# A change to a kernel

A Trainium2 kernel in Tile. Each change is traced through the code before it is run; then its result is given, and at the end why.

## The inputs

From the reference program:

~~~python
D_MODEL = 2048
BATCH = 1
SEQ = 256
DEPTH = 1
DEC_BATCH = 8
DEC_SEQ = 8
PAST_LEN = 2048
PAGE_SIZE = 128
W_A = D_MODEL // 4
N_HEADS_A = 4
CONV_K = 31
W_B = D_MODEL // 4
N_HEADS_B = 4
HEAD_B = W_B // N_HEADS_B
CHUNK = 128
W_C = D_MODEL // 2
SSM_GROUP = 16
N_GROUPS_C = W_C // SSM_GROUP
SSM_STATE = 64
W_MIX = W_A + W_B + W_C
D_IN = 2 * W_A + 2 * W_B + W_C
D_FF = -(-(8 * D_MODEL) // (3 * 256)) * 256
EPS = 1e-6
LOG_DT_MIN = -6.907755
LOG_DT_MAX = -2.302585
kernel_name = "hymba_conv_gmlp_s5_decode_step"
_first_inputs = setup_inputs
_narrow_inputs = setup_inputs
~~~

The reference program's inputs, by name, type and shape:

~~~text
x_prompt: float32 [1, 256, 2048]
x_sample: float32 [8, 8, 2048]
state_conv: float32 [1, 8, 30, 512]
state_ssm_re: float32 [1, 8, 64, 64]
state_ssm_im: float32 [1, 8, 64, 64]
g_mix: float32 [1, 2048]
w_in: float32 [1, 2048, 3072]
conv_w: float32 [1, 31, 512]
conv_b: float32 [1, 512]
ln_a_g: float32 [1, 512]
ln_a_b: float32 [1, 512]
ln_v_g: float32 [1, 512]
ln_v_b: float32 [1, 512]
w_s: float32 [1, 4, 128, 128]
b_s: float32 [1, 4, 128]
a_re: float32 [1, 64, 64]
a_im: float32 [1, 64, 64]
log_dt: float32 [1, 64]
b_re: float32 [1, 64, 64, 16]
b_im: float32 [1, 64, 64, 16]
c_re: float32 [1, 64, 16, 64]
c_im: float32 [1, 64, 16, 64]
d_skip: float32 [1, 64, 16]
w_glu: float32 [1, 64, 16, 32]
b_glu: float32 [1, 64, 32]
w_out: float32 [1, 2048, 2048]
g_ffn: float32 [1, 2048]
w_gu: float32 [1, 2048, 11264]
w_down: float32 [1, 5632, 2048]
g_final: float32 [2048]
~~~

## The kernel

This version passes the check below. Parts that the changes do not touch are left out, as marked.

~~~python
import math
from contextlib import ExitStack
import concourse.bass as bass
import concourse.tile as tile
from concourse import mybir
from concourse.masks import make_identity
F32 = mybir.dt.float32
F32R = mybir.dt.float32r
I32 = mybir.dt.int32
AF = mybir.ActivationFunctionType
ALU = mybir.AluOpType
PSUM = bass.MemoryType.PSUM
NT = 320
NP = 256
KC = 16
EPS = 1e-6
MAGIC = 12582912.0
MULT, ADD, SUB = ALU.mult, ALU.add, ALU.subtract
FF_BLOCKS = [(0, 16), (16, 32), (32, 44)]
SQH = math.sqrt(0.5)
GAP = 3
ORDER = "C0 C1 C2 K0 C3 C4 C5 C6 K1 C7 A2 U0 U1 K2 A3 V K3 U2 U3".split()
ZS, ZW, Z4 = 288, 596, 592
def build(nc, tc, I, O):
    with ExitStack() as ctx:
        ctx.enter_context(tc.manual_schedule())
        _build(ctx, nc, tc, I, O)
class Vec:
    def __init__(self, v):
        self.v, self.t = v, 0.0
    def _add(self, out, fixed, per):
        n = 1
        for d in out.shape[1:]:
            n *= d
        self.t += fixed + per * n
    def tensor_tensor(self, out, a, b, op):
        self._add(out, 0.068, 0.00104)
        return self.v.tensor_tensor(out, a, b, op=op)
    def scalar_tensor_tensor(self, out, a, s, b, op0, op1):
        self._add(out, 0.129, 0.00104)
        return self.v.scalar_tensor_tensor(out, a, s, b, op0=op0, op1=op1)
    def tensor_scalar(self, out, a, s1, s2, op0, op1=None):
        self._add(out, 0.129, 0.0006)
        if op1 is None:
            return self.v.tensor_scalar(out, a, s1, s2, op0=op0)
        return self.v.tensor_scalar(out, a, s1, s2, op0=op0, op1=op1)
    def tensor_copy(self, out, a):
        self._add(out, 0.068, 0.00104)
        return self.v.tensor_copy(out, a)
# ... lines 50 to 58 left out
class Later:
    def __init__(self, v):
        self.v, self.ops = v, []
    def __getattr__(self, name):
        return lambda *a, **k: self.ops.append(lambda: getattr(self.v, name)(*a, **k))
class Wait:
    def __init__(self, n):
        self.n = n
# ... lines 67 to 69 left out
class Side:
    def __init__(self, vec):
        self.vec, self.live, self.now, self.pe = vec, [], 0, 0.0
# ... lines 73 to 75 left out
        self.live.sort(key=lambda x: x.prio)
# ... lines 77 to 87 left out
    def run(self):
# ... lines 89 to 93 left out
        while self.vec.t <= self.pe:
# ... lines 95 to 105 left out
    def until(self, cond):
        while not cond():
# ... lines 108 to 113 left out
def _build(ctx, nc, tc, I, O):
    A, G, T = nc.scalar, nc.gpsimd, nc.tensor
    V = Vec(nc.vector)
    side = Side(V)
    wp = ctx.enter_context(tc.tile_pool(name="w", bufs=3))
    ap4 = ctx.enter_context(tc.tile_pool(name="a4", bufs=12))
    kp = ctx.enter_context(tc.tile_pool(name="k", bufs=1))
    dp = ctx.enter_context(tc.tile_pool(name="d", bufs=2, space=bass.MemoryType.DRAM))
    pacc = ctx.enter_context(tc.tile_pool(name="pacc", bufs=3, space=PSUM))
    psm = ctx.enter_context(tc.tile_pool(name="psm", bufs=2, space=PSUM))
    psc = ctx.enter_context(tc.tile_pool(name="psc", bufs=3, space=PSUM))
    mixers = ExitStack()
    mp = mixers.enter_context(tc.tile_pool(name="mix", bufs=1))
# ... lines 127 to 132 left out
    def a4(dt, name):
        return ap4.tile([128, 4, NT], dt, tag="a4", name=name)
    def tmp(tag, shape=(128, NT), dt=F32, bufs=1):
        return mp.tile(list(shape), dt, tag=tag, name=tag, bufs=bufs)
    units = []
    S = {}
    def unit(src, n, mm, cost, pre=None, post=None, whole=False, early=None):
        units.append(dict(src=src, n=n, mm=mm, cost=cost, pre=pre, post=post, whole=whole, early=early))
    def halves(u, n):
        return (slice(0, n // 2), slice(n // 2, n)) if u < 5 else (slice(0, n),)
    def load(u):
        if u < len(units):
            d = units[u]
            d["raw"] = wp.tile([128, d["n"]], F32, tag="raw", name="raw")
            for o in halves(2 * u, d["n"]):
                nc.sync.dma_start(d["raw"][:, o], d["src"][:, o])
    def split_hi(u):
        if u < len(units):
            d = units[u]
            d["hi"] = wp.tile([128, d["n"]], F32 if d["whole"] else F32R, tag="hi", name="hi")
            for o in halves(u, d["n"]):
                A.activation(d["hi"][:, o], d["raw"][:, o], AF.Copy)
    def split_lo(u):
        if u < len(units) and not units[u]["whole"]:
            d = units[u]
            d["lo"] = wp.tile([128, d["n"]], F32R, tag="lo", name="lo", bufs=2)
            for o in halves(u, d["n"]):
                V.tensor_tensor(d["lo"][:, o], d["raw"][:, o], d["hi"][:, o].bitcast(F32), op=SUB)
    class Box:
        ps = None
    def tile_units(src, rows, post, need=None, psum=acc):
        n = src.shape[1] // 128
        box = Box()
        def make(u, m):
# ... lines 167 to 171 left out
            def mm(hi, lo, a, b):
                r = rows()
                ps = box.ps[:, :NT]
                for j in range(a, b):
                    c = slice(j * 128, j * 128 + 128)
# ... lines 177 to 182 left out
        for u in range(0, n, 8):
            m = min(8, n - u)
            pre, mm = make(u, m)
            out.append((src[:, u * 128:(u + m) * 128], m * 128, mm, m * 0.44, pre,
                        (lambda: post(box.ps[:, :NT])) if u + m == n else None))
# ... lines 188 to 191 left out
    zero = tmp("g1")[:, 0:128]
    nc.vector.memset(zero, 0.0)
    wps = psm.tile([128, 512], F32, tag="sm", name="wps")
    for _ in range(11):
        T.matmul(wps[:, 0:128], zero, zero, start=True, stop=True)
    gcols = kp.tile([128, 3, KC], F32, name="gcols")
    nc.scalar.dma_start(gcols, I["gcols"])
# ... lines 199 to 201 left out
    A.activation(warm, epst, AF.Copy)
    xs = [a4(F32, "x") for _ in range(4)]
    def x_load(q, j, n):
        nc.sync.dma_start(xs[q][:, j:j + n, :], I["xT"][:, 4 * q + j:4 * q + j + n, :])
    prm = tmp("t2", (128, 256))[:, 0:96].rearrange("p (a b) -> p a b", a=3)
    nc.gpsimd.dma_start(prm, I["s5p"])
    cv = tmp("cv", (128, 4, 3))
    bgl = tmp("bgl", (128, 8, 2))
    dsk = tmp("dsk", (128, 8))
# ... lines 211 to 214 left out
    def samples(row):
        return row[:, ZS:ZS + 304].rearrange("p (s t) -> p s t", s=8)
    ones128 = kp.tile([128, 128], F32, name="ones128")
    G.memset(ones128, 1.0 / 128)
    ident = kp.tile([128, 128], F32, name="ident")
    make_identity(nc, ident)
    bds = []
    zrows = [dp.tile([128, ZW], F32, tag="zr", name="zr", bufs=4) for _ in range(4)]
    for i in range(2):
        b_ = tmp(f"bd{i}", (128, 2, 4, 5, 2, 16))
        G.memset(b_, 0.0)
# ... lines 226 to 233 stand in the diff
        big = "is" if shape[1] == NT else "ic"
        r0 = pool.tile(shape, F32, tag=big + "0", name=big + "0")
        A.activation(r0, var, AF.Abs_reciprocal_sqrt, bias=epst[:, 0:1], scale=1.0 / n)
        t = pool.tile(shape, F32, tag=big + "1", name=big + "1")
        A.activation(t, r0, AF.Square, scale=SQH / math.sqrt(n))
        if not neg:
            A.activation(r0, r0, AF.Copy, scale=-1.0)
# ... lines 241 to 244 left out
        V.scalar_tensor_tensor(r, t, 1.5, r0, op0=SUB, op1=MULT)
        yield None
        return r
    E = Later(V)
    cnt = [0]
    ppb = tmp("wv", (128, 1536))
    def pt(shape=(128, 32)):
        n = 1
        for d in shape[1:]:
            n *= d
        o = cnt[0]
        cnt[0] += n
        assert cnt[0] <= 1344
        v = ppb[:, o:o + n]
        return v if len(shape) == 2 else v.rearrange("p (a b) -> p a b", a=shape[1])
    def round_(out, x):
        E.tensor_scalar(out, x, MAGIC, None, op0=ADD)
        E.tensor_scalar(out, out, MAGIC, None, op0=SUB)
    def stt(out, a, s, b, op0, op1):
        E.scalar_tensor_tensor(out, a, s, b, op0=op0, op1=op1)
    def exp_(x):
        xc, n, r, p = pt(), pt(), pt(), pt()
        E.tensor_scalar(xc, x, -87.0, 88.0, op0=ALU.max, op1=ALU.min)
        E.tensor_scalar(n, xc, 1.4426950408889634, None, op0=MULT)
# ... lines 269 to 272 left out
        E.tensor_scalar(p, r, cs[0], None, op0=MULT)
        for c in cs[1:]:
            stt(p, p, c, r, ADD, MULT)
        E.tensor_scalar(n, n, 127.0, 8388608.0, op0=ADD, op1=MULT)
        ni = pt().bitcast(I32)
        E.tensor_copy(ni, n)
        out = pt()
# ... lines 280 to 283 left out
    da, th = pt(), pt()
    E.tensor_tensor(da, dt, ar, op=MULT)
    E.tensor_tensor(th, dt, ai, op=MULT)
    mag = exp_(da)
    mk, k5 = pt((128, 2, 32)), pt((128, 2, 32))
    E.tensor_scalar(k5[:, 0, :], th, 1.0 / math.pi, None, op0=MULT)
    E.tensor_scalar(k5[:, 1, :], th, 1.0 / math.pi, 0.5, op0=MULT, op1=SUB)
# ... lines 291 to 293 left out
    rr, r2, sp = pt((128, 2, 32)), pt((128, 2, 32)), pt((128, 2, 32))
# ... lines 295 to 297 left out
    thb = th[:, None, :].to_broadcast([128, 2, 32])
# ... lines 299 to 301 left out
    E.tensor_tensor(r2, rr, rr, op=MULT)
    cs = [(-1) ** (k // 2) / math.factorial(k) for k in range(15, 1, -2)]
    E.tensor_scalar(sp, r2, cs[0], None, op0=MULT)
# ... lines 305 to 307 left out
    hf, fr = pt((128, 2, 32)), pt((128, 2, 32))
    E.tensor_scalar(hf, k5, 0.5, None, op0=MULT)
    round_(fr, hf)
    E.tensor_tensor(fr, hf, fr, op=SUB)
    E.tensor_tensor(fr, fr, fr, op=MULT)
    E.tensor_scalar(fr[:, 0, :], fr[:, 0, :], -8.0, 1.0, op0=MULT, op1=ADD)
    E.tensor_scalar(fr[:, 1, :], fr[:, 1, :], 8.0, 1.0, op0=MULT, op1=SUB)
    E.tensor_tensor(sp, sp, fr, op=MULT)
    pw = tmp("pw", (128, 2, 5, 32))
    G.memset(pw[:, 0, 0, :], 1.0)
    G.memset(pw[:, 1, 0, :], 0.0)
# ... lines 319 to 349 stand in the diff
        V.tensor_tensor(d2, ai, ai, op=MULT)
        V.tensor_tensor(den, den, d2, op=ADD)
        V.reciprocal(rd, den)
        V.tensor_tensor(d2, den, rd, op=MULT)
        V.tensor_scalar(d2, d2, -1.0, 2.0, op0=MULT, op1=ADD)
        V.tensor_tensor(rd, rd, d2, op=MULT)
    def k_params():
        abi = pw[:, 1, 1, :]
        E.tensor_scalar(pr, pw[:, 0, 1, :], 1.0, None, op0=SUB)
        E.tensor_tensor(u1, pr, ar, op=MULT)
        E.tensor_tensor(u2, abi, ai, op=MULT)
        E.tensor_tensor(u1, u1, u2, op=ADD)
        E.tensor_tensor(kk[:, 0, :], u1, rd, op=MULT)
        E.tensor_tensor(u1, abi, ar, op=MULT)
# ... lines 364 to 377 stand in the diff
    hrows = [(xh[k // 4][:, k % 4, :], xl[k // 4][:, k % 4, :]) for k in range(KC)]
    def x_split(q, a=0, b=4):
        for j in range(a, b):
            g = gcols[:, 0, 4 * q + j:4 * q + j + 1]
            A.activation(xh[q][:, j, :], xs[q][:, j, :], AF.Copy, scale=g)
            V.scalar_tensor_tensor(xl[q][:, j, :], xs[q][:, j, :], g, xh[q][:, j, :].bitcast(F32), op0=MULT, op1=SUB)
    def norm_task():
        b, c = tmp("H", (128, 2, 4, NT)), tmp("U", (128, 2, 4, NT))
# ... lines 386 to 390 left out
        V.tensor_tensor(s, s, sq[1], op=ADD)
        yield Wait(3)
        V.tensor_tensor(sq[2], sq[2], sq[3], op=ADD)
        yield Wait(3)
        V.tensor_tensor(s, s, sq[2], op=ADD)
# ... lines 396 to 400 left out
        S["m"] = [a4(F32, "m") for _ in range(4)]
# ... lines 402 to 404 left out
        T.matmul(pv[:, :NT], ones128, ssq, start=True, stop=True)
        yield None
        S["rstd"] = yield from inv_sqrt(mp, pv[:, :NT], [128, NT], "rs", False, 16.0)
        pc = sm()
        for b_, o in enumerate((0, 128, 192)):
            T.matmul(pc[:, b_:b_ + 1], ssq[:, o:o + 128], ones128[:, 0:1], start=True, stop=True)
# ... lines 411 to 414 left out
    def post_gate(h):
        def f(ps):
            side.until(lambda: "rstd" in S)
            gs = S["gs", h] = tmp("gs", bufs=2)
            V.tensor_tensor(gs, ps, S["rstd"], op=MULT)
            A.activation(gs, gs, AF.Tanh, scale=0.5)
        return f
    def post_val(h):
        def f(ps):
            row, gs, r = S["row", h], S["gs", h], S["rstd"]
            V.scalar_tensor_tensor(gs, gs, 1.0, ps, op0=ADD, op1=MULT)
            V.scalar_tensor_tensor(row[:, 30:286], gs[:, 0:NP], 0.5, r[:, 0:NP], op0=MULT, op1=MULT)
            V.scalar_tensor_tensor(samples(row)[:, :, 30:38], gs[:, NP:].rearrange("p (s t) -> p s t", s=8), 0.5,
                                   r[:, NP:].rearrange("p (s t) -> p s t", s=8), op0=MULT, op1=MULT)
            side.add(0.3, conv_in(h))
# ... lines 430 to 441 stand in the diff
        while h and ("k", h - 1) not in S:
            yield Wait(1)
# ... lines 444 to 451 stand in the diff
            S["kps", h] = acc()
        return f
    def k_mm(h):
        def f(w, i):
            ps, z4 = S["kps", h], S["z4", h]
            o, n = (0, NP) if i < 3 else (NP, 64)
            taps = ((0, 1, 2), (3, 4, 5), (6, 7), range(8))[i]
            for j in taps:
                for g in range(4):
                    c = slice(32 * g, 32 * g + 32)
                    if i < 3:
                        x = z4[:, g, 4 * j:4 * j + NP]
                    else:
                        x = z4[:, g, ZS:ZS + 304].rearrange("p (s t) -> p s t", s=8)[:, :, 4 * j:4 * j + 8]
# ... lines 466 to 468 left out
    def k_post(h):
        def fn():
            side.until(lambda: S["of"] < 7)
            S["of"] += 1
            f = tmp("of", bufs=7)
            A.activation(f, S["kps", h][:, :NT], AF.Identity, bias=cv[:, h, 0:1])
# ... lines 475 to 479 left out
    def mix_a(h, f):
        while h and ("tail", h - 1) not in S:
# ... lines 482 to 484 left out
        T.matmul(yc[:, :NT], cent, f, start=True, stop=True)
        side.pe += 0.53
        side.add(3, mix_a_tail(h, yc, f))
    def mix_a_tail(h, yc, o):
        A.activation(o, yc[:, :NT], AF.Square)
        yield Wait(2)
        var = sm()
        T.matmul(var[:, :NT], ones128, o, start=True, stop=True)
        side.pe += 0.53
        yield Wait(2)
        r = yield from inv_sqrt(mp, var[:, :NT], [128, NT], None, True)
        V.tensor_tensor(r, yc[:, :NT], r, op=MULT)
        A.activation(o, r, AF.Tanh, scale=nhg[:, h, :], bias=hb[:, h, :])
        A.activation(r, r, AF.Identity, scale=nhg[:, h, :], bias=hb[:, h, :])
        yield Wait(2)
        V.scalar_tensor_tensor(o, o, 1.0, r, op0=ADD, op1=MULT)
        S["tail", h] = True
        stage[h] = o
    def a_units(h):
        ps = acc if h else sc
        return (tile_units(I["win"][8 + 2 * h], lambda: hrows, post_gate(h), psum=ps),
                tile_units(I["win"][9 + 2 * h], lambda: hrows, post_val(h), psum=ps))
    def post_cu(ct):
        def f(ps):
# ... lines 509 to 511 left out
            us, U = tmp("zc", (128, 4, 80), bufs=3), S["U"]
            for t, o in ((slice(0, NP), us[:, :, 0:64]), (slice(NP, NT), us[:, :, 64:80])):
                x, y = (z[:, t].rearrange("p (b r j) -> p j r b", b=8, j=4) for z in (ps, S["rstd"]))
                V.tensor_tensor(o.rearrange("p j (r b) -> p j r b", b=8), x, y, op=MULT)
            if ct % 2 == 0:
                S["du"] = dp.tile([128, 2, 4, 80], F32, tag="du", name="du")
            du = S["du"]
            side.add(0.1, u_layout(ct, us, du))
        return f
    def u_layout(ct, us, du):
        U = S["U"]
        yield Wait(2)
        nc.sync.dma_start(du[:, ct % 2], us)
        if ct % 2 == 1:
# ... lines 526 to 538 stand in the diff
            V.tensor_tensor(w1, kr, bld[:, x], op=MULT)
            yield None
            V.tensor_tensor(w2, ki, bld[:, y], op=MULT)
# ... lines 542 to 549 stand in the diff
        n, s0 = (3, 0) if step < 0 else (4, 1)
        sl = slice(p0, None if p0 + n * step < 0 else p0 + n * step, step)
        q = slice(4 * ct, 4 * ct + 4)
        def pb(ri):
            return bc(pw[:, ri, sl, q].rearrange("p s q -> p q s"))
        def xb(ri):
            return src[:, ri].unsqueeze(2).to_broadcast([128, 4, n, 16])
        for o, x, y, op in ((0, 0, 1, SUB), (1, 1, 0, ADD)):
# ... lines 558 to 564 stand in the diff
                op = ADD if op == SUB else SUB
            E.tensor_tensor(v1, v1, v2, op=op)
            yield "place"
            for g in range(2):
                s = slice(64 * g, 64 * g + 64)
                A.activation(bd[s, o, :, s0:s0 + n, g, :], v1[s], AF.Copy)
            yield None
    def power0(bd, src, slot):
        for g in range(2):
            s = slice(64 * g, 64 * g + 64)
            A.activation(bd[s, :, :, slot, g, :], src[s], AF.Copy)
    def cat(x):
        return x.rearrange("p j g c -> p (j g c)")
    def c_raw(ct):
        for k in (ct, ct + 1):
            if k < 8 and ("craw", k) not in S:
                S["craw", k] = tmp("craw", (128, 2, 4, 16), bufs=2)
                nc.gpsimd.dma_start(S["craw", k], I["s5c"][:, :, 4 * k:4 * k + 4, :])
        return S["craw", ct]
    def c_glu_w(ct):
# ... lines 585 to 598 stand in the diff
        S["P"] = True
    def c_states():
        H = S["H"] = tmp("H", (128, 2, 32, 88))
        S["F"] = tmp("F", (128, 2, 32, 9))
        S["scratch"] = tmp("lnv", (128, 2, 2, 2, 128))
        G.memset(H[:, :, :, 0], 0.0)
        side.add(0.59, c_inputs())
        for i in range(9):
            while i < 8 and side.now < S.get(("b due", i), 1e9):
                yield Wait(1)
# ... lines 609 to 614 stand in the diff
                    yield Wait(1)
                U = S["U"]
                for ri in range(2):
                    pe = sc()
                    for p in range(4):
                        T.matmul(pe[:, 80 * p:80 * p + 80], ps[ri][:, p, :], U[:, ct, p, :], start=True, stop=True)
                    A.activation(H[:, ri, 4 * ct:4 * ct + 4, 8:88], pe[:, :NT].rearrange("p (a q) -> p a q", a=4),
                                 AF.Copy)
# ... lines 623 to 626 left out
            if i < 8:
                ps = []
                for ri in range(2):
                    pt_ = sc()
                    for p in range(4):
                        T.transpose(pt_[:, 128 * p:128 * p + 128], cat(bds[i % 2][:, ri, p, 0:4]), ident)
                    P = tmp("P", (128, 4, 128), bufs=2)
                    A.activation(P, pt_.rearrange("p (a b) -> p a b", a=4), AF.Copy)
                    ps.append(P)
# ... lines 636 to 641 left out
    def recurrence(k):
        h = slice(16 * k, 16 * k + 16)
        H, F = S["H"][:, :, h], S["F"][:, :, h]
        h0 = S["h0"][:, :, h]
        wv = S["scratch"]
        def step(dst, src, p, n, to=None):
            shape = [128, 2, 16, n]
            r1, r2_ = (wv[:, k, i].rearrange("p a (b c) -> p a b c", b=16)[:, :, :, 0:n] for i in range(2))
            ar, ai = apw[:, 2:3, h, p - 1:p].to_broadcast(shape), apw[:, 0:2, h, p - 1:p].to_broadcast(shape)
            V.tensor_tensor(r1, ar, src, op=MULT)
            yield None
            V.tensor_tensor(r2_, ai, src[:, ::-1], op=MULT)
# ... lines 654 to 658 left out
        E = F[:, :, :, 1:9]
        row = [H[:, :, :, 8 * j:8 * j + 8] for j in range(11)]
        V.tensor_copy(E, row[8])
        yield None
        V.tensor_copy(row[8], h0)
        S["h0", k] = True
        yield None
        for j in range(1, 8):
            yield from step(row[j + 1] if j < 7 else E, row[j], 1, 8)
        yield from step(row[9], row[8], 1, 8)
        V.tensor_copy(row[0][:, :, :, 1:2], E[:, :, :, 0:1])
        yield "gap"
        for b in range(1, 8):
            yield from step(row[0][:, :, :, b + 1:b + 2] if b < 7 else F[:, :, :, 0:1], row[0][:, :, :, b:b + 1], 8, 1,
                            E[:, :, :, b:b + 1])
        yield from step(E, row[9], 1, 8, row[10])
        for j in range(1, 8):
            yield from step(row[j], row[0], j, 8)
        S["rec", k] = True
        if k:
            nc.gpsimd.dma_start(O["nss"], S["F"])
            S["lnv"] = tmp("lnv", (128, 2, 512))
            nc.gpsimd.dma_start(S["lnv"], I["lnv"].partition_broadcast(128))
    S["y"], S["glu"], S["T"], S["pow0"], S["mats"] = 0, 0, 0, 0, {}
    def c_mats():
        bb, m = S["bb"], S.pop("m")
        two = m[3].rearrange("p a b -> p (a b)")
        mv = [t.rearrange("p a b -> p (a b)").rearrange("p (r q s g c) -> p r q s g c", r=2, q=4, s=5, g=2)
              for t in m[:3]]
# ... lines 688 to 703 stand in the diff
                    while ("h0", 1) not in S:
                        yield Wait(1)
                    t = tmp("wv", (128, 1536))[:, 0:1280]
                    G.memset(t, 0.0)
# ... lines 708 to 716 stand in the diff
            for g in range(2):
                s = slice(64 * g, 64 * g + 64)
# ... lines 719 to 727 stand in the diff
                    T.matmul(pr_[32 * q:32 * q + 32, 0:128], bbd[:, ri, q].rearrange("p g c -> p (g c)"),
                             cat(bd[ct][:, ri, q, 0:4]), start=ri == 0, stop=ri == 1, tile_position=(0, 32 * q))
            side.pe += 0.6
# ... lines 731 to 754 stand in the diff
        H, U = S["H"], S["U"]
        side.add(0.3, c_glu())
        for i in range(8):
            while side.now < S.get(("mat due", i), 1e9) or i - S["glu"] >= 3 or ("rec", i // 4) not in S:
                yield Wait(1)
            bd, Tt = S["mats"].pop(i)
            py = sc()
            for p in range(4):
                o = py[:, 80 * p:80 * p + 80]
                T.matmul(o, cat(bd[:, 0, p, 1:5]), H[:, 0, 4 * i + p, 0:80], start=True, stop=False)
                T.matmul(o, cat(bd[:, 1, p, 1:5]), H[:, 1, 4 * i + p, 0:80], start=False, stop=False)
# ... lines 766 to 769 left out
            py = py[:, :NT].rearrange("p (a q) -> p a q", a=4)
            for c in (slice(0, 64), slice(64, 80)):
# ... lines 772 to 775 left out
    def z_layout(i, z):
        zc = S["zc", i] = tmp("zc", (128, 4, 80), bufs=3)
        dz = dp.tile([128, 4, 80], F32, tag="dz", name="dz")
# ... lines 779 to 784 left out
    def c_glu():
# ... lines 786 to 788 left out
        for ct in range(8):
            while side.now < S.get(("z due", ct), 1e9):
# ... lines 791 to 794 left out
            wg = c_glu_w(ct)
            pa, pg = sc(), sc()
            T.matmul(pg[:, :NT], wg[:, 1], zf, start=True, stop=True)
            T.matmul(pa[:, :NT], wg[:, 0], zf, start=True, stop=True)
# ... lines 799 to 801 left out
            t1, t2 = tmp("g1"), tmp("g2")
            A.activation(t2, pg[:, :NT], AF.Tanh, scale=0.5, bias=hbgl[:, ct, 1:2])
            A.activation(t1, pa[:, :NT], AF.Identity, scale=0.5, bias=hbgl[:, ct, 0:1])
# ... lines 805 to 807 left out
            o = tmp("oc")
            V.scalar_tensor_tensor(o.rearrange("p (q j) -> p j q", j=4), t2.rearrange("p (j q) -> p j q", j=4), 1.0,
                                   t1.rearrange("p (j q) -> p j q", j=4), op0=ADD, op1=MULT)
            if ct in (0, 4):
                while S["y"] < (4 if ct == 0 else 7):
                    yield Wait(1)
                half = (a4(F32R, "oh"), a4(F32R, "ol")) if ct else [tmp(f"bd{k}", (128, 4, NT), F32R) for k in range(2)]
            h, l = half[0][:, ct % 4, :], half[1][:, ct % 4, :]
            A.activation(h, o, AF.Copy)
            def rest(ct=ct, o=o, h=h, l=l):
                V.tensor_tensor(l, o, h.bitcast(F32), op=SUB)
            crows.append((h, l))
            yield Wait(2)
        rest()
        S["crows"] = crows
# ... lines 823 to 830 stand in the diff
        for h in range(4):
            for a, b in ((0, 128), (128, 192)):
                w = wst[:, h, a:b]
                G.affine_select(w, w, pattern=[[1, b - a]], base=a and 64, channel_multiplier=-1,
                                compare_op=ALU.is_ge, fill=0.0)
                yield Wait(1)
        S["masked"] = True
    def v_pre(u):
        def f():
            if u == 0:
                S["pv"] = [acc() for _ in range(3)]
        return f
    def v_early(u):
        def f():
            pk = S["pk", u] = tmp("gs", (128, NT), F32R, bufs=2)[:, 0:256].rearrange("p (a b) -> p a b", a=2)
            q, k = u // 2, 2 * (u % 2)
            for o, x in ((0, xl), (64, xh)):
                A.activation(pk[:, :, o:o + 64], x[q][:, k:k + 2, NP:], AF.Copy)
        return f
    def v_mm(u):
        def f(hi, lo, a, b):
            for j in range(a // 4, b // 4):
                k = 2 * u + j
                rh, rl = hrows[k]
                c = slice(512 * j, 512 * j + 512)
# ... lines 856 to 862 left out
    def v_post():
        side.until(lambda: S["y"] >= 5)
        vt = S["vt"] = tmp("wv", (128, 3, 512))
        p2 = S["pv"][2]
        V.tensor_scalar(vt[:, 0], S["pv"][0], S["rcol"][:, 0:1], None, op0=MULT)
        A.activation(vt[:, 1], S["pv"][1], AF.Copy, scale=S["rcol"][:, 1:2])
        A.activation(vt[0:64, 2], p2[0:64], AF.Copy)
        A.activation(vt[64:128, 2], p2[0:64], AF.Copy)
        V.tensor_tensor(vt[64:128, 2], p2[64:128], vt[64:128, 2], op=ADD)
        A.activation(vt[64:128, 2], vt[64:128, 2], AF.Copy, scale=S["rcol"][64:128, 2:3])
        S["b"] = side.add(2.5, b_task())
    def b_task():
        yield Wait(2)
        while "lnv" not in S:
# ... lines 877 to 886 left out
        for b in range(3):
            V.tensor_scalar(vt[:, b], vt[:, b], mv[:, b, 0:1], rv[:, b:b + 1], op0=SUB, op1=MULT)
# ... lines 889 to 893 left out
        nc.gpsimd.dma_start(O["ncv"], vt[64:128, 2])
        for h in range(4):
            while ("u", h) not in S or "masked" not in S:
                yield Wait(1)
            wst, o = S["wst"], S["u", h]
            px = sc()
            c = slice(128 * h, 128 * h + 128)
            T.matmul(px[:, 0:128], vt[:, 0, c], wst[:, h, 0:128], start=True, stop=True)
            T.matmul(px[:, 128:256], vt[:, 1, c], wst[:, h, 0:128], start=True, stop=True)
            T.matmul(px[:, 256:320], vt[:, 2, c], wst[:, h, 128:192], start=True, stop=True)
            side.pe += 0.6
            yield Wait(2)
            b = tmp("gs", bufs=2)
            V.tensor_tensor(b[:, 0:NP].rearrange("p (a b) -> p a b", a=2), px[:, 0:NP].rearrange("p (a b) -> p a b", a=2),
                            S["bs"][:, h, None, 0:128].to_broadcast([128, 2, 128]), op=ADD)
            V.tensor_tensor(b[:, NP:], px[:, NP:NT], S["bs"][:, h, 128:192], op=ADD)
# ... lines 910 to 913 left out
    def post_u(h):
        def f(ps):
# ... lines 916 to 919 left out
            o = S["u", h] = tmp("of", bufs=7)
            V.tensor_tensor(o, ps, S["rstd"], op=MULT)
        return f
    X = {}
    def need_c():
        side.until(lambda: "crows" in S)
        need_x()
    def need_x():
        if "xa" not in X:
# ... lines 929 to 935 stand in the diff
        t = [(a4(F32R, "oh"), a4(F32R, "ol")) for _ in range(2)]
        todo = list(range(8))
        while todo:
            ready = [j for j in todo if stage[j] is not None]
            if not ready:
                yield Wait(1)
# ... lines 942 to 945 left out
            A.activation(h, stage[j], AF.Copy)
            yield Wait(2)
            V.tensor_tensor(l, stage[j], h.bitcast(F32), op=SUB)
            S["of"] -= 1
            rows[j] = (h, l)
            yield None
    def post_oc(m):
        def f(ps):
            V.tensor_tensor(X["row"][m], ps, X["row"][m], op=ADD)
# ... lines 955 to 959 left out
    def need_ab():
        if "hh" not in Q:
            side.until(lambda: not side.live)
            mixers.close()
            fp = Q["fp"] = ctx.enter_context(tc.tile_pool(name="ffn", bufs=1))
            Q["hh"] = [fp.tile([128, 4, NT], F32R, tag=f"hh{i}", name=f"hh{i}") for i in range(4)]
            Q["hl"] = [fp.tile([128, 4, NT], F32R, tag=f"hl{i}", name=f"hl{i}") for i in range(4)]
            Q["rows"] = [(Q["hh"][k // 4][:, k % 4, :], Q["hl"][k // 4][:, k % 4, :]) for k in range(KC)]
            Q["ss"] = [fp.tile([128, NT], F32, name="ss2"), fp.tile([128, NT], F32, name="ss3")]
    def post_oab(m):
        def f(ps):
            x, fp = X["row"][m], Q["fp"]
            g = gcols[:, 1, m:m + 1]
            h, l = Q["rows"][m]
            q = fp.tile([128, NT], F32, tag="sq", name="sq", bufs=3)
            s = Q["ss"][0]
            V.tensor_tensor(x, ps, x, op=ADD)
            A.activation(h, x, AF.Copy, scale=g)
            A.activation(q, x, AF.Square)
            def rest():
                V.scalar_tensor_tensor(l, x, g, h.bitcast(F32), op0=MULT, op1=SUB)
                if m == 0:
                    G.tensor_copy(s, q)
                else:
                    (V if m == 15 else G).tensor_tensor(s, s, q, op=ADD)
                if m == 15:
                    after(1, total)
            def total():
                Q["pv"] = sm()
                T.matmul(Q["pv"][:, :NT], ones128, s, start=True, stop=True)
            after(1, rest)
        return f
    def rstd2(neg=False):
        if "rstd" not in Q:
            g = inv_sqrt(Q["fp"], Q["pv"][:, :NT], [128, NT], "rs2", neg, 16.0)
            while "rstd" not in Q:
# ... lines 996 to 1001 left out
    def post_g(f):
        def gate(ps):
            gs = Q["g", f] = Q["fp"].tile([128, NT], F32, tag="fg", name="fg", bufs=2)
# ... lines 1005 to 1012 left out
    def post_up(f):
        def fn(ps):
            fp = Q["fp"]
            if f % 4 == 0:
                if (f // 4) % 2:
                    Q["cur"] = a4(F32R, "fh"), a4(F32R, "fl")
                else:
                    Q["cur"] = (fp.tile([128, 4, NT], F32R, tag="fh", name="fh", bufs=4),
                                fp.tile([128, 4, NT], F32R, tag="fl", name="fl", bufs=4))
            ub = fp.tile([128, NT], F32, tag="fu", name="fu", bufs=2)
# ... lines 1023 to 1025 left out
            A.activation(h, ub, AF.Copy)
            V.tensor_tensor(l, ub, h.bitcast(F32), op=SUB)
            frows[f] = (h, l)
        return fn
    def post_d(b, m):
        def fn(ps):
# ... lines 1032 to 1038 left out
            if m == 0:
                A.activation(warm, epst, AF.Abs_reciprocal_sqrt)
                G.tensor_copy(s, q)
            elif m < 15:
                G.tensor_tensor(s, s, q, op=ADD)
            else:
                Q["pv"] = sm()
                T.matmul(Q["pv"][:, :NT], ones128, s, start=True, stop=False)
                T.matmul(Q["pv"][:, :NT], ones128, q, start=False, stop=True)
# ... lines 1048 to 1055 left out
    for t in ORDER:
        if t[0] == "A":
            a_tiles(int(t[1]))
        elif t[0] == "K":
            h = int(t[1])
            unit(I["cwd"][h], 1024, k_mm(h), 5.1, k_pre(h), k_post(h), whole=True)
        elif t[0] == "C":
            add_tile(I["win"][int(t[1])], lambda: hrows, post_cu(int(t[1])))
        elif t[0] == "U":
            add_tile(I["win"][16 + int(t[1])], lambda: hrows, post_u(int(t[1])))
        else:
            for u in range(8):
                unit(I["wv"][u], 1024, v_mm(u), 3.7, v_pre(u), v_post if u == 7 else None, early=v_early(u))
    for m in range(16):
        add_tile(I["wout"][m][:, 1024:2048], lambda: S["crows"], post_oc(m), need=need_c)
    for m in range(16):
        add_tile(I["wout"][m][:, 0:1024], lambda: X["ab"], post_oab(m), need=need_ab)
    def gate_up(b):
        for f in range(*FF_BLOCKS[b]):
            add_tile(I["wgu"][f], lambda: Q["rows"], post_g(f))
            add_tile(I["wgu"][44 + f], lambda: Q["rows"], post_up(f))
    def down(b):
        f0, f1 = FF_BLOCKS[b]
        for m in range(16):
            add_tile(I["wdn"][m][:, f0 * 128:f1 * 128], lambda: [frows[f] for f in range(f0, f1)], post_d(b, m))
# ... lines 1081 to 1093 left out
    for f in E.ops[:8]:
# ... lines 1095 to 1102 left out
    V.t = 0.0
    for u, d in enumerate(units):
# ... lines 1105 to 1120 left out
        if u == 0:
            V.tensor_tensor(cent, ident, ones128, op=SUB)
            for p in range(4):
                s = slice(32 * p, 32 * p + 32)
                A.activation(id32[s, :], ident[s, s], AF.Copy)
            A.activation(gcols[:, 2], gcols[:, 2], AF.Copy, scale=-1.0)
        if u == 1:
            for t, n in ((cv, "cv"), (bgl, "bgl"), (dsk, "dsk")):
                nc.sync.dma_start(t, I[n])
        if u == 4:
            A.activation(hbgl, bgl, AF.Copy, scale=0.5)
            A.activation(nhg, cv[:, :, 1:2], AF.Copy, scale=-0.5)
# ... lines 1133 to 1145 stand in the diff
        n = d["n"] // 128
        for i in range(4):
            if d["whole"]:
                d["mm"](d["hi"], i)
            else:
                d["mm"](d["hi"], d["lo"], n * i // 4, n * i // 4 + n // 4)
            side.pe += d["cost"] / 4
# ... lines 1153 to 1155 left out
        for k in ("raw", "hi", "lo", "mm", "pre", "post"):
# ... lines 1157 to 1161 left out
    def rows(q, a, b):
        return X["xa"][q][:, a:b, :]
    for E, q, a, b in ((G, 3, 0, 2), (G, 3, 2, 4), (V, 0, 0, 1), (V, 0, 1, 4), (V, 1, 0, 4), (V, 2, 0, 3), (V, 2, 3, 4)):
        E.tensor_tensor(rows(q, a, b), rows(q, a, b), r[:, None, :].to_broadcast([128, b - a, NT]), op=MULT)
    for E, q, a, b in ((nc.sync, 0, 0, 1), (nc.scalar, 0, 1, 4), (nc.sync, 3, 0, 2), (nc.scalar, 1, 0, 4),
                       (nc.sync, 3, 2, 4), (nc.scalar, 2, 0, 3), (nc.sync, 2, 3, 4)):
        E.dma_start(O["yT"][:, 4 * q + a:4 * q + b, :], rows(q, a, b))
_OUT = {
    "yT": (128, 16, 320), "rows": (4, 128, ZW), "nss": (128, 2, 32, 9), "ncv": (64, 512),
}
def layout(i):
# ... lines 1173 to 1179 left out
    a["xT"] = x.T.reshape(16, 128, 320).transpose(1, 0, 2)
# ... lines 1181 to 1185 left out
    a["wv"] = w[:, 1536:2048].reshape(8, 2, 128, 512).transpose(0, 2, 1, 3).reshape(8, 128, 1024)
# ... lines 1187 to 1196 left out
    rows = a["rows"] = np.zeros((4, 128, ZW), np.float32)
    rows[:, :, ZS:ZS + 304].reshape(4, 128, 8, 38)[..., 0:30] = f["state_conv"][0].reshape(8, 30, 4, 128).transpose(2, 3, 0, 1)
    a["lnv"] = np.stack([f["ln_v_g"][0], f["ln_v_b"][0]])
    bs = f["b_s"][0]
    a["bs"] = np.concatenate([bs, np.tile(bs[:, :8], (1, 8))], 1)
    ws = f["w_s"][0]
    wst = np.zeros((128, 4, 192), np.float32)
    wst[:, :, 0:128] = ws.transpose(2, 0, 1)
    for s in range(8):
        wst[64 + 8 * s:72 + 8 * s, :, 128 + 8 * s:136 + 8 * s] = ws[:, :8, :8].transpose(2, 0, 1)
    a["wst"] = wst
# ... lines 1208 to 1214 left out
    a["h0"] = np.stack([pairs(f["state_ssm_re"][0].transpose(1, 2, 0)), pairs(f["state_ssm_im"][0].transpose(1, 2, 0))], 1)
    a["dsk"] = f["d_skip"][0].reshape(8, 128).T
    a["bgl"] = f["b_glu"][0].reshape(8, 8, 2, 16).transpose(1, 3, 0, 2).reshape(128, 8, 2)
    wg = f["w_glu"][0].reshape(8, 8, 16, 2, 16)
    wb = np.zeros((8, 8, 16, 2, 8, 16), np.float32)
    for g in range(8):
        wb[:, g, :, :, g, :] = wg[:, g]
    a["wglu"] = wb.reshape(8, 128, 2, 128)
    return {k: np.ascontiguousarray(v) for k, v in a.items()}
def unlayout(r):
    import numpy as np
    y = r["yT"].transpose(2, 1, 0).reshape(320, 2048)
    ncp = r["rows"][:, :, 256:286].transpose(2, 0, 1).reshape(1, 1, 30, 512)
    ncs = r["rows"][:, :, ZS:ZS + 304].reshape(4, 128, 8, 38)[..., 8:].transpose(2, 3, 0, 1).reshape(1, 8, 30, 512)
# ... lines 1229 to 1233 left out
def kernel(**inputs):
# ... lines 1235 to 1238 left out
    I = {k: nc.dram_tensor(f"in_{k}", v.shape, F32, kind="ExternalInput").ap() for k, v in arrays.items()}
    O = {k: nc.dram_tensor(f"out_{k}", s, F32, kind="ExternalOutput").ap() for k, s in _OUT.items()}
# ... lines 1241 to 1244 left out
~~~

## The check

Each version is built for the chip and then run in the instruction-level simulator with its race detector on. The run must end, and the outputs must be finite and agree with the reference within bounds. A version can fail by a data race, a semaphore race, a deadlock, NaN or inf, wrong values, a read of memory that it has not written, or a refusal by the build. The simulator fills memory that was never written with NaN and refuses most reads of bytes that still belong to an earlier tile. Tile gives a tile its slot at its first write; tiles of one tag take their slots in the order in which the code first writes them, while other ready work may be reordered; a deadlock over slots is found when the kernel is built.

## Change 1, to the kernel above

~~~diff
--- before.py
+++ after.py
@@ -226,8 +226,9 @@
         bds.append(b_)
     bbd = tmp("bbd", (128, 2, 4, 2, 16))
     G.memset(bbd, 0.0)
-    kpad = tmp("kpad", (128, 7 * 32))
-    G.memset(kpad[:, 0:96], 0.0)
+    dks = [dp.tile([128, 224], F32, tag="dk", name="dk") for _ in range(2)]
+    for t in dks:
+        nc.scalar.dma_start(t[:, 0:96], zero[:, 0:96])
     cent = kp.tile([128, 128], F32, name="cent")
     id32 = kp.tile([128, 32], F32, name="id32")
     def inv_sqrt(pool, var, shape, tag, neg, n=1.0):
@@ -319,31 +320,8 @@
     E.tensor_tensor(pw[:, 0, 1, :], mag, sp[:, 1, :], op=MULT)
     E.tensor_tensor(pw[:, 1, 1, :], mag, sp[:, 0, :], op=MULT)
     u1, u2 = pt(), pt()
-    def cmul(o, x, y):
-        E.tensor_tensor(u1, pw[:, 0, x, :], pw[:, 0, y, :], op=MULT)
-        E.tensor_tensor(u2, pw[:, 1, x, :], pw[:, 1, y, :], op=MULT)
-        E.tensor_tensor(pw[:, 0, o, :], u1, u2, op=SUB)
-        E.tensor_tensor(u1, pw[:, 0, x, :], pw[:, 1, y, :], op=MULT)
-        E.tensor_tensor(u2, pw[:, 1, x, :], pw[:, 0, y, :], op=MULT)
-        E.tensor_tensor(pw[:, 1, o, :], u1, u2, op=ADD)
-    cmul(2, 1, 1)
-    cmul(3, 2, 1)
-    cmul(4, 2, 2)
-    apw = tmp("apw", (128, 3, 32, 8))
-    apu = tmp("t1", (128, 256)).rearrange("p (i a b) -> p i a b", i=2, a=32)
-    for i in range(2):
-        E.tensor_copy(apw[:, 2 - i, :, 0], pw[:, i, 4, :])
-    for n in (1, 2, 4):
-        x = [apw[:, 2 - i, :, 0:n] for i in range(2)]
-        y = [apw[:, 2 - i, :, n - 1:n].to_broadcast([128, 32, n]) for i in range(2)]
-        v1, v2 = apu[:, 0, :, 0:n], apu[:, 1, :, 0:n]
-        for i, j, op in ((0, 0, SUB), (1, 1, ADD)):
-            E.tensor_tensor(v1, x[0], y[j], op=MULT)
-            E.tensor_tensor(v2, x[1], y[1 - j], op=MULT)
-            E.tensor_tensor(apw[:, 2 - i, :, n:2 * n], v1, v2, op=op)
-    E.tensor_scalar(apw[:, 0], apw[:, 1], -1.0, None, op0=MULT)
     pr, kk = pt(), tmp("kk", (128, 2, 32))
-    rd = tmp("rd", (128, 32))
+    rd = tmp("oc")[:, 0:32]
     def rd_params(V):
         den, d2 = (tmp(t)[:, 0:32] for t in ("g1", "g2"))
         V.tensor_tensor(den, ar, ar, op=MULT)
@@ -364,14 +342,43 @@
         E.tensor_tensor(u2, pr, ai, op=MULT)
         E.tensor_tensor(u1, u1, u2, op=SUB)
         E.tensor_tensor(kk[:, 1, :], u1, rd, op=MULT)
+    rd_params(E)
+    k_params()
+    kk_done = len(E.ops)
+    def cmul(o, x, y):
+        n = o.stop - o.start
+        v1, v2 = (v[:, 0:n] for v in (w1, w2))
+        xr, xi = (pw[:, i, x:x + 1, :].to_broadcast([128, n, 32]) for i in range(2))
+        E.tensor_tensor(v1, xr, pw[:, 0, y, :], op=MULT)
+        E.tensor_tensor(v2, xi, pw[:, 1, y, :], op=MULT)
+        E.tensor_tensor(pw[:, 0, o, :], v1, v2, op=SUB)
+        E.tensor_tensor(v1, xr, pw[:, 1, y, :], op=MULT)
+        E.tensor_tensor(v2, xi, pw[:, 0, y, :], op=MULT)
+        E.tensor_tensor(pw[:, 1, o, :], v1, v2, op=ADD)
+    w1, w2 = pt((128, 2, 32)), pt((128, 2, 32))
+    cmul(slice(2, 3), 1, slice(1, 2))
+    cmul(slice(3, 5), 2, slice(1, 3))
+    apw = tmp("apw", (128, 3, 32, 8))
+    apu = tmp("t1", (128, 256)).rearrange("p (i a b) -> p i a b", i=2, a=32)
+    for i in range(2):
+        E.tensor_copy(apw[:, 2 - i, :, 0], pw[:, i, 4, :])
+    for n in (1, 2, 4):
+        x = [apw[:, 2 - i, :, 0:n] for i in range(2)]
+        y = [apw[:, 2 - i, :, n - 1:n].to_broadcast([128, 32, n]) for i in range(2)]
+        v1, v2 = apu[:, 0, :, 0:n], apu[:, 1, :, 0:n]
+        for i, j, op in ((0, 0, SUB), (1, 1, ADD)):
+            E.tensor_tensor(v1, x[0], y[j], op=MULT)
+            E.tensor_tensor(v2, x[1], y[1 - j], op=MULT)
+            E.tensor_tensor(apw[:, 2 - i, :, n:2 * n], v1, v2, op=op)
+    E.tensor_scalar(apw[:, 0], apw[:, 1], -1.0, None, op0=MULT)
     def params():
         for i, f in enumerate(E.ops[8:]):
             f()
-            if i % 3 == 2:
+            if i + 8 == kk_done:
+                S["kk"] = True
+            if i % 2 == 1:
                 yield Wait(1)
-        S["kk"] = True
-    rd_params(E)
-    k_params()
+        S["params"] = True
     def bc(x, n=16):
         return x.unsqueeze(len(x.shape)).to_broadcast(list(x.shape) + [n])
     xh, xl = [a4(F32R, "xh") for _ in range(4)], [a4(F32R, "xl") for _ in range(4)]
@@ -430,12 +437,11 @@
         return f
     def row_load(h):
         S["row", h] = tmp("row", (128, ZW), bufs=2)
-        nc.sync.dma_start(S["row", h], I["rows"][h])
+        G.dma_start(S["row", h], I["rows"][h])
     def conv_in(h):
         row = zrows[h]
         yield Wait(2)
-        nc.sync.dma_start(row, S["row", h])
-        nc.sync.dma_start(O["rows"][h], S["row", h])
+        G.dma_start(row, S["row", h])
         yield Wait(5)
         if h < 2:
             row_load(h + 2)
@@ -444,8 +450,8 @@
         z4 = S["z4", h] = tmp("z4", (128, 4, Z4))
         base = row[0:1, 0:1]
         for g in range(4):
-            nc.sync.dma_start(z4[:, g], bass.AP(tensor=base.tensor, offset=base.offset + 32 * g * ZW,
-                                                ap=[[1, 4], [ZW, 32], [1, Z4]]))
+            G.dma_start(z4[:, g], bass.AP(tensor=base.tensor, offset=base.offset + 32 * g * ZW,
+                                           ap=[[1, 4], [ZW, 32], [1, Z4]]))
     def k_pre(h):
         def f():
             side.until(lambda: ("z4", h) in S)
@@ -526,13 +532,13 @@
             yield Wait(5)
             for j in range(4):
                 nc.sync.dma_start(U[32 * j:32 * j + 32, ct - 1:ct + 1],
-                                  du[:, :, j, :].rearrange("(p g) t q -> g t p q", p=4))
+                            du[:, :, j, :].rearrange("(p g) t q -> g t p q", p=4))
             S["U due", ct // 2] = side.now + 4
     def bb_task():
         while "kk" not in S:
             yield Wait(1)
         bb = S["bb"] = tmp("bb", (128, 2, 32, 16))
-        w12 = tmp("wv", (128, 2, 32, 16))
+        w12 = tmp("H", (128, 2, 32, 16))
         w1, w2 = w12[:, 0], w12[:, 1]
         kr, ki = bc(kk[:, 0, :]), bc(kk[:, 1, :])
         for o, x, y, op in ((0, 0, 1, SUB), (1, 1, 0, ADD)):
@@ -542,8 +548,6 @@
             yield "gap"
             V.tensor_tensor(bb[:, o], w1, w2, op=op)
             yield None
-        h0 = S["h0"] = tmp("wv", (128, 1536))[:, 0:512].rearrange("p (a b c) -> p a b c", a=2, b=32)
-        nc.gpsimd.dma_start(h0, I["h0"])
         side.add(0.6, c_states())
         side.add(0.7, c_mats())
     def powers(E, bd, ct, src, p0, step, tags):
@@ -558,7 +562,6 @@
             t_ = tags[2 * o:2 * o + 2] if len(tags) == 4 else tags
             v1, v2 = (tmp(t, (128, 320 if t[0] == "g" else 256))[:, 0:64 * n].rearrange("p (a b c) -> p a b c", a=4, b=n) for t in t_)
             E.tensor_tensor(v1, pb(0), xb(x), op=MULT)
-            yield None
             E.tensor_tensor(v2, pb(1), xb(y), op=MULT)
             yield "gap"
             if step > 0:
@@ -585,14 +588,14 @@
         for k in (ct, ct + 1):
             if k < 8 and ("wg", k) not in S:
                 S["wg", k] = tmp("wg", (128, 2, 128), bufs=2)
-                nc.sync.dma_start(S["wg", k], I["wglu"][k])
+                G.dma_start(S["wg", k], I["wglu"][k])
         return S["wg", ct]
     def c_inputs():
         src = S["src"] = [S["bb"][:, :, 4 * ct:4 * ct + 4, :] for ct in range(8)]
         for ct in range(8):
             while ct - S["T"] >= 2:
                 yield Wait(1)
-            for y in powers(V, bds[ct % 2], ct, src[ct], 3, -1, ("t1", "t2", "g1", "g2")):
+            for y in powers(V, bds[ct % 2], ct, src[ct], 3, -1, ("g1", "g2")):
                 if y == "place":
                     yield Wait(2)
             S["b due", ct] = side.now + 3
@@ -609,6 +612,11 @@
             if i < 8:
                 power0(bds[i % 2], S["src"][i], 3)
                 yield Wait(2)
+            if i == 1:
+                while "params" not in S:
+                    yield Wait(1)
+                h0 = S["h0"] = tmp("wv", (128, 1536))[:, 0:512].rearrange("p (a b c) -> p a b c", a=2, b=32)
+                nc.gpsimd.dma_start(h0, I["h0"])
             ct = i - 1
             if ct >= 0:
                 while side.now < S.get(("U due", ct // 2), 1e9):
@@ -688,16 +696,11 @@
         bd = mv + [bds[0], None] + mv
         raw = {}
         def pool():
-            while "P" not in S:
-                yield Wait(1)
-            c_raw(0)
             for t in m[:3]:
-                G.memset(t, 0.0)
-                yield Wait(1)
+                A.activation(t, ones128[:, None, 0:1].to_broadcast([128, 4, NT]), AF.Copy, scale=0.0)
+                yield None
             for ct in range(8):
-                while S["pow0"] < ct:
-                    yield Wait(1)
-                raw[ct] = r = c_raw(ct)
+                r = c_raw(ct)
                 while ct >= 3 and "E" not in S or ct >= 5 and S["y"] < ct - 4:
                     yield Wait(1)
                 if ct == 4:
@@ -708,9 +711,13 @@
                     bd[4] = t.rearrange("p (r q s g c) -> p r q s g c", r=2, q=4, s=5, g=2)
                     yield Wait(1)
                 V.tensor_scalar(r[:, 1], r[:, 1], -1.0, None, op0=MULT)
-                for y in powers(V, bd[ct], ct, r, 1, 1, ("t1", "t2", "g1", "g2") if ct < 5 else ("t1", "t2")):
+                yield None
+                power0(bd[ct], r, 0)
+                for y in powers(V, bd[ct], ct, r, 1, 1, ("t1", "t2")):
                     if y == "place":
-                        yield Wait(3)
+                        yield Wait(2)
+                    else:
+                        yield None
                 S["pow due", ct] = side.now + 1
         side.add(0.69, pool())
         for ct in range(8):
@@ -719,9 +726,6 @@
                 A.activation(bbd[s, :, :, g, :], bb[s, :, 4 * ct:4 * ct + 4, :], AF.Copy)
             while side.now < S.get(("pow due", ct), 1e9):
                 yield Wait(1)
-            power0(bd[ct], raw[ct], 0)
-            S["pow0"] = ct + 1
-            yield Wait(3)
             pr_ = sc()
             for q in range(4):
                 for ri in range(2):
@@ -731,24 +735,24 @@
             side.add(0.4, mat_t(ct, pr_, bd[ct], two))
             yield Wait(2)
     def mat_t(ct, pr_, bd, two):
-        while ct and ("kpad", ct - 1) not in S:
+        while ct > 1 and ("kpad", ct - 2) not in S:
             yield Wait(1)
-        A.activation(kpad[:, 128:224], pr_[:, 32:128], AF.Copy)
-        yield Wait(3)
-        V.scalar_tensor_tensor(kpad[:, 96:128], id32, dsk[:, ct:ct + 1], pr_[:, 0:32], op0=MULT, op1=ADD)
+        kpad = tmp("kpad", (128, 128), bufs=2)
+        A.activation(kpad[:, 32:128], pr_[:, 32:128], AF.Copy)
+        V.scalar_tensor_tensor(kpad[:, 0:32], id32, dsk[:, ct:ct + 1], pr_[:, 0:32], op0=MULT, op1=ADD)
         if ct in (0, 1, 5, 6):
             o = 512 * (ct % 5)
             Tt = two[:, o:o + 512].rearrange("p (a b) -> p a b", a=4)
         else:
             Tt = tmp("Tt", (128, 4, 128)) if ct in (2, 7) else tmp("P", (128, 4, 128), bufs=2)
-        dk = dp.tile([128, 224], F32, tag="dk", name="dk")
-        yield Wait(5)
-        nc.sync.dma_start(dk, kpad)
+        dk = dks[ct % 2]
+        yield Wait(2)
+        nc.sync.dma_start(dk[:, 96:224], kpad)
         S["kpad", ct] = True
-        yield Wait(1)
+        yield Wait(3)
         for j in range(4):
             nc.sync.dma_start(Tt[32 * j:32 * j + 32],
-                              dk[:, (3 - j) * 32:(3 - j) * 32 + 128].rearrange("(p g) x -> g p x", p=4))
+                        dk[:, (3 - j) * 32:(3 - j) * 32 + 128].rearrange("(p g) x -> g p x", p=4))
         S["mats"][ct] = bd, Tt
         S["mat due", ct] = side.now + 3
     def c_out():
@@ -823,8 +827,8 @@
     def b_load():
         t = tmp("z4", (128, 2, 4, 192))
         bs, wst = S["bs"], S["wst"] = t[:, 0], t[:, 1]
-        nc.sync.dma_start(bs, I["bs"].partition_broadcast(128))
-        nc.sync.dma_start(wst, I["wst"])
+        G.dma_start(bs, I["bs"].partition_broadcast(128))
+        G.dma_start(wst, I["wst"])
         side.add(0.8, b_mask())
     def b_mask():
         wst = S["wst"]
@@ -929,7 +933,7 @@
             X["xa"] = [a4(F32, "xa") for _ in range(4)]
             X["row"] = [X["xa"][k // 4][:, k % 4, :] for k in range(KC)]
             for q in range(4):
-                nc.gpsimd.dma_start(X["xa"][q], I["xT"][:, 4 * q:4 * q + 4, :])
+                nc.sync.dma_start(X["xa"][q], I["xT"][:, 4 * q:4 * q + 4, :])
             side.add(6, split_ab())
     def split_ab():
         rows = X["ab"] = [None] * 8
@@ -1133,13 +1137,18 @@
             A.activation(hb, cv[:, :, 2:3], AF.Copy, scale=0.5)
         if u == 2:
             side.add(0.9, norm_task())
+        if u in (100, 102, 104, 106):
+            h = (u - 100) // 2
+            nc.sync.dma_start(O["rows"][h], zrows[h])
         if u == 2:
             nc.sync.dma_start(bld, I["s5b"])
             row_load(0)
             row_load(1)
         if u == 0:
             side.add(0.5, params())
-        if u == 9:
+        if u == 6:
+            c_raw(0)
+        if u == 6:
             side.add(0.65, bb_task())
         if d["pre"]:
             d["pre"]()
~~~

### Trace

1. Hunks in order.
 - `kpad` loses its SBUF tile and memset; two DRAM tiles `dks` (tag `dk`) get columns 0:96 from `zero`.
 - `cmul` and `apw` move after `rd_params(E)`/`k_params()`; `cmul` handles slices with `w1, w2` from `pt`; `rd` moves to tag `oc`; `params` emits two ops per wait, sets `S["kk"]` early and `S["params"]` at the end.
 - Row loads, `zrows` stores, `z4`, `wg`, `bs` and `wst` move to the gpsimd queue; `O["rows"]` is stored from `zrows[h]` at units 100 to 106; `xa` moves to sync.
 - `bb_task` scratch goes from `wv` to `H`; `h0` goes to `c_states` at `i == 1`, behind `params`.
 - `c_inputs` uses tags `g1`,`g2`; `pool` loses its "P" wait, clears `m` on ScalarE, does `power0` itself and uses `t1`,`t2`.
 - `mat_t` uses a two-slot 128-column `kpad`; `bb_task` starts at unit 6.

2. `dks`. `nc.vector.memset(zero, 0.0)` writes 128 columns of a `g1` tile before the DMAs read 96. The next `g1` tile is `den`, whose first write waits for the release of `zero`, DMA reads included. `mat_t` writes `dk[:, 96:224]`, 128 columns, from `kpad`. Reads run from 96:224 at j=0 to 0:128 at j=3, so all 224 columns have a writer. For ct=2 the store into `dks[0]` overwrites what ct=0's four loads read; it is the same tile, so the write-after-read is tracked. Layout: the old 96:128 diagonal block is now `kpad[:, 0:32]` landing at 96:128, and the old 128:224 is `kpad[:, 32:128]`. Same values.

3. `mat_t` lost `Wait(3)` between the ScalarE and VectorE reads of `pr_`, both in one bank. Can they collide? The Trainium skill's PSUM page says two engines in one bank and quadrant raise an error, reads included. Waits in the side tasks only shape emission; Tile tracks same-bank pairs of two engines inside a tensor and serializes them.

4. `cmul` indices. `cmul(slice(2, 3), 1, slice(1, 2))` gives n=1, power 2 = 1·1. `cmul(slice(3, 5), 2, slice(1, 3))` gives n=2: 3 = 2·1 and 4 = 2·2. Sources 1:3 and outputs 3:5 do not overlap. `w1, w2` are bound before the first call; those in `bb_task` are its own locals. `pt` grows by 128: visible requests are th/da 64, mk/k5 128, rr/r2/sp 192, hf/fr 128, u1/u2 64, pr 32, two exponentials (if `dt` is one) about 384, plus 128, near 1120 against 1344. The unseen requests must fit the rest.

5. `S["kk"]`. `kk_done` is the op count after `k_params`; the flag is set after index `kk_done` itself, so every `kk` write precedes it. `rd` in `oc` is last read in `k_params`; the next `oc` tile is in `c_glu`, far later. `prm` in `t2` (holding `ar`, `ai`) is also finished by then.

6. `H` order: `norm_task`'s `b`, then `w12`, then the state tile. Could `w12` be written while `b` has later readers? The gate posts run `side.until(lambda: "rstd" in S)`, and `rstd` follows the sums of squares. Norm starts at unit 2, while `kk` comes after some 80 ops at two per step, around unit 10. The final `H` is memset after `bb_task` has emitted its last read. In order.

7. `h0`/`wv`. `ppb` shares `wv`, and `params` still writes there after `kk`. The added `while "params" not in S` precedes the `h0` tile, so its first write follows the last `ppb` use. `recurrence` reads `S["h0"]` after the states are in; the `wv` use at ct=4 waits for `("h0", 1)`.

8. `c_inputs` reads `pw` at 3,2,1 with no explicit wait on `params`. Can it be emitted before powers 2 and 3? After `kk` eleven `cmul` ops remain, about six steps at priority 0.5, ahead of everything named here. Between them stand six `bb_task` ops of 512 elements, about 0.6 µs each, 3.6 µs in total, each with its own `yield`. That normally spans six or more steps. Ordering is by priorities and `yield`s, not by a flag; most lines of `run` are left out.

9. `pool` reads `pw` 1..4 and takes `t1`, where `apu` sits until the end of `params`, some 33 ops or 17 steps after `kk`. If its `t1` tile were first written between two `apu` uses, the slot wait would sit ahead of `apu`'s later ops in the same queue. What comes first: `bb_task` (3.6 µs), then `c_inputs` at 0.59 for ct 0 and 1 (12 ops of about 0.27 µs, 3.2 µs), then `pool` at 0.69. With `params` taking about 0.25 µs and the lo split about 0.27 µs of each step, roughly 0.3 µs remains. `pool` may slip in during a "place" wait, so the margin is thin. The printed lines show no definite crossing.

10. `pool` otherwise. ScalarE writes `m` from a broadcast of initialized `ones128` with scale 0: finite zeros over [128, 4, 320]. `power0` follows the negation and the ct≥3 and ct≥5 guards, so reused `bd` tiles are not overwritten early; `bd[4]` is set before use. `craw` for ct+1 takes ct−1's slot, whose readers are already emitted since `power0` moved before the next `c_raw`.

11. Queues. The plain fp32 copies on gpsimd do not transpose and are legal as SWDGE. `O["rows"]` reads the DRAM tile `zrows[h]`, filled over all 596 columns by `G.dma_start(row, S["row", h])` after `post_val`; unit 100 lies well past the mixers, and Tile orders the tracked store before the read. `kpad` grows 128 bytes and `rd` gives back 128.

12. Forecast. Values, layouts and guards agree everywhere printed. The riskiest access is `pool`'s `t1` write and `pw` read against the unfinished `params`; it rests on priority 0.5 rather than a flag, and would end in a build deadlock or an unwritten read if crossed. The counts favour `params` finishing first, so a pass is the likelier outcome.

Verdict before the run: it passes the check (chance of passing: 66 in 100).

### Result

The version deadlocked.

~~~text
DeadlockException: Deadlock detected!
Tile craw_965 (needed by I-966, InstDMACopy from kernel.py::585) is waiting for a slot of tag 'craw' (without tag= or offset=, a tile's tag is its name) of pool 'mix' (bufs=2); all of that tag's slots are held by craw_495, craw_497.
Tile t1_831 (needed by I-833, InstTensorTensor from kernel.py::38) is waiting for a slot of tag 't1' (without tag= or offset=, a tile's tag is its name) of pool 'mix' (bufs=1); all of that tag's slots are held by t1_145.
If the tiles on a line above must be live at the same time, raise bufs= for their tag or give some of them another tag.
  line 1250, in kernel: with tile.TileContext(nc) as tc:
~~~

## Trying a fix

Step 9 names this crossing: `t1_145` is `apu`, and `t1_831`, first written by `I-833`, is `pool`'s tile. `craw_965` waits behind it, for `craw_495` or `craw_497`. `pool` needs a wait on `params`; `c_inputs`, step 8's unflagged `pw` reader, gets the same.

~~~diff
--- before.py
+++ after.py
@@ -593,4 +593,6 @@
     def c_inputs():
         src = S["src"] = [S["bb"][:, :, 4 * ct:4 * ct + 4, :] for ct in range(8)]
+        while "params" not in S:
+            yield Wait(1)
         for ct in range(8):
             while ct - S["T"] >= 2:
@@ -700,4 +702,6 @@
                 A.activation(t, ones128[:, None, 0:1].to_broadcast([128, 4, NT]), AF.Copy, scale=0.0)
                 yield None
+            while "params" not in S:
+                yield Wait(1)
             for ct in range(8):
                 r = c_raw(ct)
~~~

Both waits put every power computation behind the last use of `apu` and the last write of `pw`, so neither the slot of `t1` nor an unwritten power can be met early. `params` waits for no other task, so no cycle is added, and no tile grows. The risk is the shifted emission order: the shared tags `g1`, `g2` and `P` rest partly on the budget and on left-out guards, where a second fault could show. Chance of passing: 77 in 100.

The patched version passed the check.

The run confirms that the order now given is enough for the check; the patched version was not run on a chip. The patch cures the fault. The wait in `pool` orders the two `t1` tiles; no run tested the one in `c_inputs` alone. That one orders more than its `pw` reads need, since it also waits for the `apw` ops, and gives up that overlap. The old `params` wait in `c_states` is now redundant.

## Why change 1 failed

The section on the check gives the rule: a tile takes its slot at its first write. The message gives `bufs=1` for `t1`, so the next tile's first write must come after `apu`'s last use in VectorE's order. Before the change, `S["kk"]` was set after all of `params`, and only then could `bb_task` start `c_mats`; `pool` also waited for "P".

On a chip. The build stops while the instructions are being ordered, so no program exists and nothing reaches a chip.

The trace in hindsight. Step 9 found the exact crossing, then closed it by a time estimate: "The printed lines show no definite crossing." It counted all of `c_inputs` for ct 0 and 1 ahead of `pool` and treated a slip during a "place" wait as a thin margin. But priority 0.69 gets turns during the first ct, and before `t1` `pool` needs only three ScalarE clears, one negation and the two ScalarE copies of `power0`. `params` is held to two ops a step by `if i % 2 == 1:`, so spare VectorE budget does not speed it. The printed code had no flag between `apu` and the `t1` of `pool`; that was reason to forecast a deadlock.

The count after `kk` is 32 ops (11 `cmul`, 21 `apw`), or 16 steps, not 33 and 17.

Step 8 likewise leaned on priorities and `yield`s: the `pw` reads in `c_inputs` had no flag either. Whether they would go wrong was not run; the patched version's wait orders them. Step 12 named the right place and a deadlock, but ranked them below a pass.

To carry over. When a completion flag is moved earlier in a task and another task reuses a tag whose slots that task's tiles still hold, check that a flag or the fixed order of the code puts the last use of the tile whose slot is needed before the new tile's first write; priorities and a modelled time budget do not guarantee it.
